# A change to a kernel

A Trainium2 kernel in Tile for eight cores. Each change is traced through the code before it is run; then its result is given, and at the end why.

## The inputs

From the reference program:

~~~python
D_MODEL = 1024
BATCH = 1
SEQ = 256
DEPTH = 1
PLE_DIM = 256
SGU_CHUNK = 128
SGU_GROUPS = 8
SGU_WIDTH = D_MODEL
SGU_GROUP_DIM = SGU_WIDTH // SGU_GROUPS
ATT_HEADS = 16
HEAD_DIM = 64
ATT_WIDTH = ATT_HEADS * HEAD_DIM
MOBA_BLOCK = 256
MOBA_TOPK = 3
Q_CHUNK = 64
REL_BUCKETS = 32
REL_MAX_DIST = 1024
D_FF = 4 * D_MODEL
EPS = 1e-6
SPLITS = (SGU_WIDTH, SGU_WIDTH, ATT_WIDTH, ATT_WIDTH, ATT_WIDTH, D_MODEL, D_MODEL)
IN_COLS = sum(SPLITS)
kernel_name = "hybrid_gmlp_moba_gated_block"
_gather_blocks = jax.vmap(jax.vmap(lambda blocks, idx: blocks[idx]))
_drawn_inputs = setup_float32
def setup_float32(seed: int = 0) -> dict:
    key = jax.random.key(0)
    ks = jax.random.split(key, 20)
    f32 = jnp.float32
    nrm = lambda k, shape, s: jax.random.normal(k, shape, f32) * s
    L = DEPTH
    return {
        "x": nrm(ks[0], (BATCH, SEQ, D_MODEL), 1.0),
        "p": nrm(ks[1], (DEPTH, BATCH, SEQ, PLE_DIM), 1.0),
        "norm_mix_g": 1.0 + nrm(ks[2], (L, D_MODEL), 0.05),
        "w_in": nrm(ks[3], (L, D_MODEL, IN_COLS), D_MODEL ** -0.5),
        "w_sgu_spatial": nrm(ks[4], (L, SGU_GROUPS, SGU_CHUNK, SGU_CHUNK), SGU_CHUNK ** -0.5),
        "b_sgu_spatial": 1.0 + nrm(ks[5], (L, SGU_GROUPS, SGU_CHUNK), 0.1),
        "ln_v_g": 1.0 + nrm(ks[6], (L, SGU_WIDTH), 0.05),
        "ln_v_b": nrm(ks[7], (L, SGU_WIDTH), 0.02),
        "rel_bias": nrm(ks[8], (REL_BUCKETS, ATT_HEADS), 0.5),
        "w_out": nrm(ks[9], (L, D_MODEL, D_MODEL), D_MODEL ** -0.5),
        "norm_ffn_g": 1.0 + nrm(ks[10], (L, D_MODEL), 0.05),
        "w_ff1": nrm(ks[11], (L, D_MODEL, D_FF), D_MODEL ** -0.5),
        "w_ff2": nrm(ks[12], (L, D_FF, D_MODEL), D_FF ** -0.5),
        "norm_ple_g": 1.0 + nrm(ks[13], (L, D_MODEL), 0.05),
        "w_ple_gate": nrm(ks[14], (L, D_MODEL, D_MODEL), D_MODEL ** -0.5),
        "w_ple_proj": nrm(ks[15], (L, PLE_DIM, D_MODEL), PLE_DIM ** -0.5),
        "norm_final_g": 1.0 + nrm(ks[16], (D_MODEL,), 0.05),
    }
def setup_float32(seed=0):
    import zlib
    import numpy as np
    out = dict(_drawn_inputs(seed))
    spreads = {}
    factors = {'ln_v_g': 4.606, 'ln_v_b': 8.0, 'norm_ple_g': 25.019}
    for name, (base, spread) in spreads.items():
        noise = np.random.default_rng([zlib.crc32(name.encode()), seed]).standard_normal(out[name].shape)
        drawn = base * np.exp(spread * noise) if base else spread * noise
        out[name] = __import__('jax').numpy.asarray(drawn.astype(out[name].dtype))
    for name, factor in factors.items():
        out[name] = (out[name] * factor).astype(out[name].dtype)
    return out
def setup_inputs():
    return {k: jnp.asarray(v).astype(jnp.bfloat16) for k, v in setup_float32(0).items()}
~~~

## The kernel

This version passes the check below. Lines that stand in the diff are not repeated here, as marked.

~~~python
import numpy as np
import ml_dtypes
import concourse.bass as bass
from concourse import mybir
BF = mybir.dt.bfloat16
F32 = mybir.dt.float32
ALU = mybir.AluOpType
ACTF = mybir.ActivationFunctionType
AX = mybir.AxisListType
G = [list(range(8))]
EPS = 1e-6
NEG = -1e30
CORES = ("core_a", "core_b", "hbm")
def input_shard_spec():
    return {
        "p": (None, None, CORES, None),
        "w_sgu_spatial": (None, CORES, None, None),
        "b_sgu_spatial": (None, CORES, None),
        "ln_v_g": (None, CORES),
        "ln_v_b": (None, CORES),
        "rel_bias": (None, CORES),
        "w_out": (None, None, CORES),
        "norm_ffn_g": (None, CORES),
        "w_ff1": (None, None, CORES),
        "w_ff2": (None, CORES, None),
    }
def bucket_of(n):
    if n < 16:
        return n
    nf = np.float32(n)
    v = np.log(nf / np.float32(16)) / np.float32(np.log(64.0)) * np.float32(16)
    return min(16 + int(v), 31)
def consts():
    oh = np.zeros((33, 384), np.float32)
    for m in range(384):
        d = 255 - m
        oh[bucket_of(d) if d >= 0 else 32, m] = 1
    sel = np.zeros((128, 64), np.float32)
    for b in range(2):
        for q in range(128):
            sel[q, b * 32 + b * 16 + q % 16] = 1
# ... lines 42 to 48 stand in the diff
    return oh, eye, cst, grp
def kernel(tc, ins, outs):
    nc = tc.nc
    out = outs[0]
    oh_np, eye_np, cst_np, grp_np = consts()
    bf = ml_dtypes.bfloat16
    oh_d = nc.inline_tensor(oh_np.astype(bf), name="onehot_c")
    eye_d = nc.inline_tensor(eye_np.astype(bf), name="eye_c")
    cst_d = nc.inline_tensor(cst_np.astype(bf), name="cst_c")
    grp_d = nc.inline_tensor(grp_np, name="grp_c")
# ... lines 59 to 65 stand in the diff
        def bcast(stream, out_ap, in_ap, **kw):
            with tc.collective(replica_groups=G, shared_outs=[out_ap], sems=1, stream=stream) as cc:
# ... lines 68 to 105 stand in the diff
        wd = {}
        for nm in ["v", "u", "q", "k", "va", "ga", "gb"]:
            s = names.index(nm)
            w[nm] = sb.tile([128, 8, 128], BF, name="w_" + nm)
            src = wsrc[s, :, :, bass.ds(pid, 1), :].rearrange("p k r c -> p k (r c)")
# ... lines 111 to 118 stand in the diff
                nc.sync.dma_start(out=bs[:], in_=ins["b_sgu_spatial"][0])
                nc.sync.dma_start(out=bb[:], in_=ins["ln_v_b"][0:1, :].to_broadcast((128, 128)))
        after(wd["k"], wd["v"])
        after(wd["va"], wd["u"])
        after(wd["ga"], wd["q"])
        after(wd["gb"], wd["k"])
        xo = sb.tile([128, 2, 128], BF, name="xo")
        d = nc.sync.dma_start(
            out=xo[:],
            in_=x0.rearrange("(b p) (r c) -> p b r c", p=128, r=8)[:, :, bass.ds(pid, 1), :].rearrange("p b r c -> p b (r c)"),
        )
        after(d, wd["va"])
        wo = sb.tile([128, 8, 128], BF, name="wo")
        dwo = nc.sync.dma_start(out=wo[:], in_=ins["w_out"][0].rearrange("(p k) n -> p k n", k=8))
        after(dwo, wd["va"])
        wf1 = sb.tile([128, 8, 512], BF, name="wf1")
        wf2 = sb.tile([128, 4, 1024], BF, name="wf2")
        wg = sb.tile([128, 8, 1024], BF, name="wg")
        wp = sb.tile([128, 2, 1024], BF, name="wp")
# ... lines 138 to 143 stand in the diff
        dwp = nc.sync.dma_start(out=wp[:], in_=ins["w_ple_proj"][0].rearrange("(k p) n -> p k n", p=128))
        dwg = [nc.sync.dma_start(out=wg[:, h:h + 1, :],
# ... lines 146 to 198 stand in the diff
        nc.vector.tensor_copy(u_sb[:], u_ps[0:2, 0:384])
        u_dr = dr.tile([2, 384], BF, name="u_dr")
        nc.gpsimd.dma_start(out=u_dr[:], in_=u_sb[:])
# ... lines 202 to 219 stand in the diff
                nc.tensor.matmul(t[:, 0:256], w[nm][:, k, :], hT[:, k, :], start=(k == 0), stop=(k == 7))
            return t
        def projN(nm):
            t = ps()
            for b in range(2):
                for k in range(8):
                    nc.tensor.matmul(t[:, b * 128:(b + 1) * 128], hT[:, k, b * 128:(b + 1) * 128], w[nm][:, k, :],
                                     start=(k == 0), stop=(k == 7))
            return t
        v_ps = projN("v")
        vg = sb.tile([128, 2, 128], F32, name="vg")
        nc.scalar.activation(vg[:].rearrange("p b c -> p (b c)"), v_ps[:, 0:256], ACTF.Gelu_apprx_tanh)
        st = sb.tile([128, 2, 6], F32, name="st")
        for b in range(2):
            nc.vector.bn_stats(st[:, b, :], vg[:, b, :])
        sta = sb.tile([128, 8, 12], F32, name="sta")
        bcast("e0", sta[:], st[:].rearrange("p b c -> p (b c)"), repeat="R p f -> S p R f")
# ... lines 237 to 316 stand in the diff
            after(d, img)
        mga = sb.tile([128, 8, 256], BF, name="mga")
        bcast("e1", mga[:], mg[:], repeat="R (a b) f -> S (R a) b f", sizes={"b": 8})
        x1_ps = ps()
# ... lines 321 to 326 stand in the diff
        xg = sb.tile([128, 256], BF, name="xg")
        ixg = nc.vector.tensor_scalar(xg[:], x1_ps[:, 0:256], vT2[:, 8:9], None, ALU.mult)
        for d in (df1[3], df2[0], df2[1], df2[2]):
            after(d, ixg)
        after(df2[3], df1[3])
        after(dwp, df2[0])
        after(dwg[0], df2[1])
        after(dwg[1], df2[2])
        after(dwg[2], df2[3])
        after(dwg[3], dwp)
        xr = sb.tile([128, 256], BF, name="xr")
        nc.scalar.activation(xr[:], x1_ps[:, 0:256], ACTF.Copy)
        xga = sb.tile([128, 8, 256], BF, name="xga")
# ... lines 340 to 345 stand in the diff
            for k in range(8):
                nc.tensor.matmul(f[:, 0:256], wf1[:, k, m * 128:(m + 1) * 128], xga[:, k, :],
                                 start=(k == 0), stop=(k == 7))
            r = sb.tile([128, 256], F32, name=f"r{m}")
            nc.scalar.activation(r[:], f[:, 0:256], ACTF.Relu)
            nc.vector.tensor_tensor(act[:, m, :, :].rearrange("p b (s a) -> p s b a", s=8),
                                    r[:].rearrange("p (s b a) -> p s b a", s=8, b=2),
                                    f[:, 0:256].rearrange("p (s b a) -> p s b a", s=8, b=2), ALU.mult)
# ... lines 354 to 369 stand in the diff
        x1t_ps = ps()
        for R in range(8):
            j = R // 2
            c0 = (R % 2) * 128
            nc.tensor.matmul(x1t_ps[32 * j:32 * j + 32, c0:c0 + 128], xra[:, R, :], ident[:], start=True, stop=True)
        x1t = sb.tile([128, 256], F32, name="x1t")
        nc.vector.tensor_copy(x1t[:], x1t_ps[:, 0:256])
        def meansq(name, src, scratch):
            s1 = sb.tile([128, 1], F32, name=name + "_s")
# ... lines 379 to 395 stand in the diff
                nc.tensor.matmul(pj_ps[32 * j:32 * j + 32, 0:256], pT2[:, kk, :], wp[:, kk, j * 256:(j + 1) * 256],
# ... lines 397 to 417 stand in the diff
        x2T = sb.tile([128, 2, 4, 32], BF, name="x2T")
        for c in range(2):
# ... lines 420 to 425 stand in the diff
                nc.tensor.matmul(g_ps[32 * j:32 * j + 32, 0:256], x2T[:, k % 2, k // 2, :],
                                 wg[:, k, j * 256:(j + 1) * 256], start=(k == 0), stop=(k == 7), skip_group_check=True)
        tg = sb.tile([128, 256], F32, name="tg")
        nc.scalar.activation(tg[:], g_ps[:, 0:256], ACTF.Tanh, scale=rs3h[:])
        gp = sb.tile([128, 256], F32, name="gp")
        nc.vector.scalar_tensor_tensor(gp[:], tg[:], 1.0, pj[:], ALU.add, ALU.mult)
# ... lines 432 to 444 stand in the diff
~~~

## The check

Each version is built for the chip and then run in the instruction-level simulator with its race detector on. The run must end, and the outputs must be finite and agree with the reference within bounds. A version can fail by a data race, a semaphore race, a deadlock, NaN or inf, wrong values, a read of memory that it has not written, or a refusal by the build. The simulator fills memory that was never written with NaN and refuses most reads of bytes that still belong to an earlier tile. Tile gives a tile its slot at its first write; tiles of one tag take their slots in the order in which the code first writes them, while other ready work may be reordered; a deadlock over slots is found when the kernel is built.

## Change 1, to the kernel above

~~~diff
--- before.py
+++ after.py
@@ -42,7 +42,7 @@
     grp = np.zeros((128, 128), np.float32)
     for i in range(128):
         for j in range(128):
-            grp[i, j] = 1.0 if i % 32 == j % 32 else 0.0
+            grp[i, j] = 1.0 / 1024 if i % 32 == j % 32 else 0.0
     eye = np.eye(128, dtype=np.float32)
     low = np.tril(np.ones((128, 128), np.float32))
     cst = np.concatenate([eye[:, ::-1], low, sel], axis=1)
@@ -59,7 +59,7 @@
     with (
         tc.sbuf_pool(name="sb", bufs=1) as sb,
         tc.tile_pool(name="dr", bufs=1, space=bass.MemoryType.DRAM) as dr,
-        tc.psum_pool(name="pp", bufs=8) as pp,
+        tc.psum_pool(name="pp", bufs=7) as pp,
     ):
         def ps(shape=(128, 512), dt=F32):
             return pp.tile(list(shape), dt, tag="ps", name="ps")
@@ -68,38 +68,42 @@
                 (recv,) = cc.sems
                 inc = cc.remote_dma_broadcast_einops(out_ap, in_ap, remote_sem=recv, **kw)
                 cc.wait_inc(recv, inc, acquire=[out_ap])
-        pid = nc.sync.partition_id()
         def after(dma, *insts):
             for i in insts:
                 tc.add_manual_dep(dma.ins, i.ins.name,
                                   mybir.DependencyInfo(mybir.DependencyClass.Sync, mybir.DependencyReason.DATA),
                                   reason="queue order")
         xs = sb.tile([128, 2, 1024], BF, name="xs")
-        x0 = ins["x"][0]
-        for b in range(2):
-            nc.scalar.dma_start(out=xs[:, b, :], in_=x0[b * 128:(b + 1) * 128, :])
         ident = sb.tile([128, 128], BF, name="ident")
-        nc.scalar.dma_start(out=ident[:], in_=eye_d[:, :])
         vec = sb.tile([32, 128], BF, name="vec")
-        nc.vector.memset(vec[:], 0.0)
         tab = sb.tile([33, 2], BF, name="tab")
-        nc.vector.memset(tab[32:33, :], NEG)
         oh = sb.tile([33, 384], BF, name="oh")
-        nc.gpsimd.dma_start(out=vec[0:8, :], in_=ins["norm_mix_g"][0].rearrange("(k p) -> k p", p=128))
-        nc.gpsimd.dma_start(out=tab[0:32, :], in_=ins["rel_bias"][:, :])
-        nc.gpsimd.dma_start(out=oh[:], in_=oh_d[:, :])
         cst = sb.tile([128, 320], BF, name="cst")
         jrev = cst[:, 0:128]
         low = cst[:, 128:256]
         sel = cst[:, 256:320].rearrange("p (a b) -> p a b", a=2)
         ws = sb.tile([128, 128], BF, name="ws")
         vec2 = sb.tile([32, 128], BF, name="vec2")
-        nc.vector.memset(vec2[:], 0.0)
         bs = sb.tile([1, 128], BF, name="bs")
         bb = sb.tile([128, 128], BF, name="bb")
         grp = sb.tile([128, 128], F32, name="grp")
         pw = sb.tile([32, 256], BF, name="pw")
         gf = sb.tile([128, 256], BF, name="gf")
+        dum = sb.tile([128, 512], BF, name="dum")
+        ones = sb.tile([1, 128], BF, name="ones")
+        nc.vector.memset(dum[:], 0.0)
+        nc.vector.memset(tab[32:33, :], NEG)
+        nc.vector.memset(vec[:], 0.0)
+        nc.vector.memset(vec2[:], 0.0)
+        nc.vector.memset(ones[:], 1.0)
+        x0 = ins["x"][0]
+        nc.sync.dma_start(out=tab[0:32, :], in_=ins["rel_bias"][:, :])
+        nc.scalar.dma_start(out=xs[:, 1, :], in_=x0[128:256, :])
+        nc.sync.dma_start(out=xs[:, 0, :], in_=x0[0:128, :])
+        nc.sync.dma_start(out=oh[:], in_=oh_d[:, :])
+        nc.scalar.dma_start(out=vec[0:8, :], in_=ins["norm_mix_g"][0].rearrange("(k p) -> k p", p=128))
+        nc.sync.dma_start(out=ident[:], in_=eye_d[:, :])
+        pid = nc.sync.partition_id()
         wsrc = ins["w_in"][0].rearrange("(k p) (s r c) -> s p k r c", p=128, s=7, r=8)
         w = {}
         names = ["u", "v", "q", "k", "va", "ga", "gb"]
@@ -111,8 +115,8 @@
             wd[nm] = nc.sync.dma_start(out=w[nm][:], in_=src)
             if nm == "u":
                 nc.sync.dma_start(out=cst[:], in_=cst_d[:, :])
+            if nm == "q":
                 nc.sync.dma_start(out=ws[:], in_=ins["w_sgu_spatial"][0, 0])
-            if nm == "q":
                 nc.sync.dma_start(out=vec2[0:8, :], in_=ins["norm_ple_g"][0].rearrange("(k p) -> k p", p=128))
                 nc.sync.dma_start(out=vec2[8:9, :], in_=ins["norm_ffn_g"][:, :])
                 nc.sync.dma_start(out=vec2[9:10, :], in_=ins["ln_v_g"][:, :])
@@ -138,6 +142,11 @@
         df1 = [nc.sync.dma_start(out=wf1[:, 2 * h:2 * h + 2, :],
                                  in_=ins["w_ff1"][0, h * 256:(h + 1) * 256, :].rearrange("(k p) n -> p k n", p=128))
                for h in range(4)]
+        nc.sync.dma_start(out=grp[:], in_=grp_d[:, :])
+        nc.sync.dma_start(out=pw[:], in_=ins["p"][0, 0])
+        for j in range(4):
+            nc.sync.dma_start(out=gf[32 * j:32 * j + 32, :],
+                              in_=ins["norm_final_g"][j * 256:(j + 1) * 256].unsqueeze(0).to_broadcast((32, 256)))
         df2 = [nc.sync.dma_start(out=wf2[:, h:h + 1, :],
                                  in_=ins["w_ff2"][0, h * 128:(h + 1) * 128, :].rearrange("(k p) n -> p k n", p=128))
                for h in range(4)]
@@ -146,53 +155,23 @@
                                  in_=ins["w_ple_gate"][0, h * 128:(h + 1) * 128, :].rearrange("(k p) n -> p k n", p=128))
                for h in range(8)]
         after(df1[0], wd["ga"])
-        nc.sync.dma_start(out=grp[:], in_=grp_d[:, :])
-        nc.sync.dma_start(out=pw[:], in_=ins["p"][0, 0])
-        for j in range(4):
-            nc.sync.dma_start(out=gf[32 * j:32 * j + 32, :],
-                              in_=ins["norm_final_g"][j * 256:(j + 1) * 256].unsqueeze(0).to_broadcast((32, 256)))
-        ones = sb.tile([1, 128], BF, name="ones")
-        nc.vector.memset(ones[:], 1.0)
+        dps = pp.tile([128, 512], F32, tag="dm", name="dm", bufs=1)
+        def warm(n):
+            for _ in range(n):
+                nc.tensor.matmul(dps[:], dum[:, 0:128], dum[:], start=True, stop=True)
         nh = sb.tile([128, 2], F32, name="nh")
         nc.vector.memset(nh[:], -0.5)
-        def rsqrt_of(name, ssum, n, scale):
+        eps = sb.tile([1, 128], F32, name="eps")
+        nc.vector.memset(eps[:], EPS)
+        one = sb.tile([1, 1], F32, name="one")
+        nc.vector.memset(one[:], 1.0)
+        def rsq(name, o, ms, n):
             t = sb.tile([128, n], F32, name=name + "_m")
-            nc.vector.tensor_scalar(t[:], ssum, scale, EPS, ALU.mult, ALU.add)
-            r = sb.tile([128, n], F32, name=name)
-            nc.gpsimd.tensor_tensor(r[:], t[:], nh[:, 0:n], ALU.pow)
-            return r
-        vt_ps = ps((128, 1024), BF)
-        nc.tensor.transpose(vt_ps[:, 0:32], vec[:], ident[0:32, 0:32])
-        vT = sb.tile([128, 32], F32, name="vT")
-        nc.vector.tensor_copy(vT[:], vt_ps[:, 0:32])
-        vt2_ps = ps((128, 1024), BF)
-        nc.tensor.transpose(vt2_ps[:, 0:32], vec2[:], ident[0:32, 0:32])
-        vT2 = sb.tile([128, 32], F32, name="vT2")
-        nc.vector.tensor_copy(vT2[:], vt2_ps[:, 0:32])
-        ssq = sb.tile([128, 2], F32, name="ssq")
-        junk = sb.tile([128, 1024], BF, name="junk")
-        junk2 = sb.tile([128, 1024], BF, name="junk2")
-        nc.scalar.activation(junk[:], xs[:, 0, :], ACTF.Square, accum_out=ssq[:, 0:1])
-        nc.vector.scalar_tensor_tensor(junk2[:], xs[:, 1, :], 1.0, xs[:, 1, :], ALU.mult, ALU.mult,
-                                       accum_out=ssq[:, 1:2])
-        rx = rsqrt_of("rx", ssq[:], 2, 1.0 / 1024)
-        xn = sb.tile([128, 2, 1024], BF, name="xn")
-        for b in range(2):
-            nc.vector.tensor_scalar(xn[:, b, :], xs[:, b, :], rx[:, b:b + 1], None, ALU.mult)
-        hT = sb.tile([128, 8, 256], BF, name="hT")
-        for q in range(4):
-            tp = ps((128, 1024), BF)
-            for i in range(2):
-                for b in range(2):
-                    k = 2 * q + i
-                    nc.tensor.transpose(tp[:, i * 256 + b * 128:i * 256 + b * 128 + 128],
-                                        xn[:, b, k * 128:(k + 1) * 128], ident[:])
-            for i in range(2):
-                k = 2 * q + i
-                if i == 0:
-                    nc.vector.tensor_scalar(hT[:, k, :], tp[:, i * 256:(i + 1) * 256], vT[:, k:k + 1], None, ALU.mult)
-                else:
-                    nc.scalar.activation(hT[:, k, :], tp[:, i * 256:(i + 1) * 256], ACTF.Copy, scale=vT[:, k:k + 1])
+            nc.vector.tensor_scalar(t[:], ms, EPS, None, ALU.add)
+            nc.gpsimd.tensor_tensor(o, t[:], nh[:, 0:n], ALU.pow)
+        gl = sb.tile([1, 1], F32, name="gl")
+        nc.scalar.activation(gl[:], ones[0:1, 0:1], ACTF.Gelu_apprx_tanh)
+        warm(7)
         u_ps = ps()
         nc.tensor.matmul(u_ps[0:2, 0:384], tab[:], oh[:], start=True, stop=True)
         u_sb = sb.tile([2, 384], BF, name="u_sb")
@@ -202,18 +181,38 @@
         hk = sb.tile([128, 2, 256], BF, name="hk")
         ud = u_dr[:]
         hank = bass.AP(tensor=ud.tensor, offset=ud.offset, ap=[[1, 128], [384, 2], [1, 256]])
+        warm(4)
+        ssq = [sb.tile([128, 1], F32, name=f"ssq{b}") for b in range(2)]
+        junk = sb.tile([128, 1024], BF, name="junk")
+        junk2 = sb.tile([128, 1024], BF, name="junk2")
+        nc.scalar.activation(junk[:], xs[:, 0, :], ACTF.Square, scale=1.0 / 32, accum_out=ssq[0][:])
+        nc.vector.scalar_tensor_tensor(junk2[:], xs[:, 1, :], 1.0 / 1024, xs[:, 1, :], ALU.mult, ALU.mult,
+                                       accum_out=ssq[1][:])
+        rx = [sb.tile([128, 1], F32, name=f"rx{b}") for b in range(2)]
+        for b in range(2):
+            rsq("rx", rx[b][:], ssq[b][:], 1)
         nc.gpsimd.dma_start(out=hk[:], in_=hank)
-        wsm = sb.tile([128, 128], BF, name="wsm")
-        nc.vector.tensor_tensor(wsm[:], ws[:], low, ALU.mult)
-        wt_ps = ps((128, 1024), BF)
-        nc.tensor.transpose(wt_ps[:, 0:128], wsm[:], ident[:])
-        wsT = sb.tile([128, 128], BF, name="wsT")
-        nc.vector.tensor_copy(wsT[:], wt_ps[:, 0:128])
-        p2_ps = ps()
-        nc.tensor.matmul(p2_ps[:, 0:128], bb[:], wsT[:], start=True, stop=False)
-        nc.tensor.matmul(p2_ps[:, 0:128], ones[:], bs[:], start=False, stop=True)
-        p2 = sb.tile([128, 128], F32, name="p2")
-        nc.vector.tensor_copy(p2[:], p2_ps[:, 0:128])
+        vt_ps = ps((128, 1024), BF)
+        nc.tensor.transpose(vt_ps[:, 0:32], vec[:], ident[0:32, 0:32])
+        xn = sb.tile([128, 2, 1024], BF, name="xn")
+        nc.vector.tensor_scalar(xn[:, 0, :], xs[:, 0, :], rx[0][:], None, ALU.mult)
+        vT = sb.tile([128, 32], F32, name="vT")
+        nc.vector.tensor_copy(vT[:], vt_ps[:, 0:32])
+        nc.vector.tensor_scalar(xn[:, 1, :], xs[:, 1, :], rx[1][:], None, ALU.mult)
+        hT = sb.tile([128, 8, 256], BF, name="hT")
+        warm(4)
+        for q in range(2):
+            tps = [ps((128, 1024), BF) for _ in range(4)]
+            for b in range(2):
+                for i in range(4):
+                    k = 4 * q + i
+                    nc.tensor.transpose(tps[i][:, b * 128:b * 128 + 128], xn[:, b, k * 128:(k + 1) * 128], ident[:])
+            for i in range(4):
+                k = 4 * q + i
+                if i % 2 == 0:
+                    nc.vector.tensor_scalar(hT[:, k, :], tps[i][:, 0:256], vT[:, k:k + 1], None, ALU.mult)
+                else:
+                    nc.scalar.activation(hT[:, k, :], tps[i][:, 0:256], ACTF.Copy, scale=vT[:, k:k + 1])
         def projT(nm):
             t = ps()
             for k in range(8):
@@ -237,80 +236,94 @@
         u_ps2 = projT("u")
         ug = sb.tile([128, 256], F32, name="ug")
         nc.scalar.activation(ug[:], u_ps2[:, 0:256], ACTF.Gelu_apprx_tanh)
+        ex = sb.tile([1, 1], F32, name="ex")
+        nc.scalar.activation(ex[:], ug[0:1, 0:1], ACTF.Exp)
         q_ps = projT("q")
         qT = sb.tile([128, 256], BF, name="qT")
-        nc.scalar.activation(qT[:], q_ps[:, 0:256], ACTF.Copy, scale=0.125)
+        nc.vector.tensor_scalar(qT[:], q_ps[:, 0:256], 0.125, None, ALU.mult)
+        wsm = sb.tile([128, 128], BF, name="wsm")
+        nc.vector.tensor_tensor(wsm[:], ws[:], low, ALU.mult)
+        wt_ps = ps((128, 1024), BF)
+        nc.tensor.transpose(wt_ps[:, 0:128], wsm[:], ident[:])
+        nc.tensor.transpose(wt_ps[:, 128:160], vec2[:], ident[0:32, 0:32])
+        wsT = sb.tile([128, 160], BF, name="wsT")
+        nc.vector.tensor_copy(wsT[:, 0:128], wt_ps[:, 0:128])
+        vT2 = sb.tile([128, 32], F32, name="vT2")
+        nc.vector.tensor_copy(vT2[:], wt_ps[:, 128:160])
         k_ps = projT("k")
         kT = sb.tile([128, 256], BF, name="kT")
         nc.vector.tensor_copy(kT[:], k_ps[:, 0:256])
-        P = []
+        p2_ps = ps()
+        nc.tensor.matmul(p2_ps[:, 0:128], bb[:], wsT[:, 0:128], start=True, stop=False)
+        nc.tensor.matmul(p2_ps[:, 0:128], ones[:], bs[:], start=False, stop=True)
+        p2 = sb.tile([128, 128], F32, name="p2")
+        nc.scalar.activation(p2[:], p2_ps[:, 0:128], ACTF.Copy)
         den = sb.tile([128, 4], F32, name="den")
         mx = sb.tile([128, 4], F32, name="mx")
-        for h in range(2):
-            r0 = 64 * h
-            e = sb.tile([128, 384], F32, name=f"e{h}")
-            pn = sb.tile([128, 384], BF, name=f"pn{h}")
-            for i, (c0, c1) in enumerate([(0, 128), (128, 384)]):
-                c = 2 * h + i
-                n = c1 - c0
-                s_ps = ps()
-                nc.tensor.matmul(s_ps[:, 0:n], qT[r0:r0 + 64, i * 128:(i + 1) * 128], kT[r0:r0 + 64, 0:n],
-                                 start=True, stop=False)
-                nc.tensor.matmul(s_ps[:, 0:n], jrev, hk[:, h, 256 - n:256] if i == 0 else hk[:, h, :], start=False, stop=True)
-                nc.vector.tensor_reduce(mx[:, c:c + 1], s_ps[:, 0:n], AX.X, ALU.max, negate=True)
-                nc.scalar.activation(e[:, c0:c1], s_ps[:, 0:n], ACTF.Exp, bias=mx[:, c:c + 1],
-                                     accum_out=den[:, c:c + 1])
-            P.append((e, pn))
         rden = sb.tile([128, 4], F32, name="rden")
-        for h in range(2):
-            e, pn = P[h]
-            nc.vector.reciprocal(rden[:, 2 * h:2 * h + 2], den[:, 2 * h:2 * h + 2])
-            for i, (c0, c1) in enumerate([(0, 128), (128, 384)]):
-                c = 2 * h + i
-                nc.vector.tensor_scalar(pn[:, c0:c1], e[:, c0:c1], rden[:, c:c + 1], None, ALU.mult)
+        e = sb.tile([128, 2, 384], BF, name="e")
+        pn = sb.tile([128, 2, 384], BF, name="pn")
+        cols = [(0, 128), (128, 384)]
+        for i, (c0, c1) in enumerate(cols):
+            n = c1 - c0
+            s_ps = ps()
+            for h in range(2):
+                r0 = 64 * h
+                o = s_ps[:, h * n:(h + 1) * n]
+                nc.tensor.matmul(o, jrev, hk[:, h, 256 - n:256], start=True, stop=False)
+                nc.tensor.matmul(o, qT[r0:r0 + 64, i * 128:(i + 1) * 128], kT[r0:r0 + 64, 0:n], start=False, stop=True)
+            nc.vector.tensor_reduce(mx[:, 2 * i:2 * i + 2], s_ps[:, 0:2 * n].rearrange("p (h n) -> p h n", h=2),
+                                    AX.X, ALU.max, negate=True)
+            for h in range(2):
+                nc.scalar.activation(e[:, h, c0:c1], s_ps[:, h * n:(h + 1) * n], ACTF.Exp,
+                                     bias=mx[:, 2 * i + h:2 * i + h + 1], accum_out=den[:, 2 * i + h:2 * i + h + 1])
+        mv = sb.tile([128, 2, 2], F32, name="mv")
+        for b in range(2):
+            nc.vector.bn_aggr(mv[:, b, :], sta[:, :, b * 6:(b + 1) * 6])
+        rv = sb.tile([128, 2], F32, name="rv")
+        rsq("rv", rv[:], mv[:, :, 1], 2)
         va_ps = projN("va")
         va = sb.tile([128, 2, 128], BF, name="va")
-        nc.scalar.activation(va[:].rearrange("p b c -> p (b c)"), va_ps[:, 0:256], ACTF.Copy)
-        y_ps = ps()
+        nc.scalar.activation(va[:].rearrange("p b c -> p (b c)"), va_ps[:, 0:256], ACTF.Copy, scale=0.5)
+        for i, (c0, c1) in enumerate(cols):
+            nc.vector.reciprocal(rden[:, 2 * i:2 * i + 2], den[:, 2 * i:2 * i + 2])
+            for h in range(2):
+                nc.vector.tensor_scalar(pn[:, h, c0:c1], e[:, h, c0:c1], rden[:, 2 * i + h:2 * i + h + 1], None, ALU.mult)
+        pT = []
         for h in range(2):
-            pn = P[h][1]
             t = ps((128, 1024), BF)
-            nc.tensor.transpose(t[:, 0:128], pn[:, 0:128], ident[:])
-            nc.tensor.transpose(t[:, 128:256], pn[:, 128:256], ident[:])
-            nc.tensor.transpose(t[:, 256:384], pn[:, 256:384], ident[:])
-            pT = sb.tile([128, 384], BF, name=f"pT{h}")
-            nc.scalar.activation(pT[:], t[:, 0:384], ACTF.Copy)
-            yo = y_ps[64 * h:64 * h + 64, :]
-            nc.tensor.matmul(yo[:, 0:256], va[:, 0, 64 * h:64 * h + 64], pT[:, 0:256], start=True, stop=False)
-            nc.tensor.matmul(yo[:, 128:256], va[:, 1, 64 * h:64 * h + 64], pT[:, 256:384], start=False, stop=True)
-        mv = sb.tile([128, 2, 2], F32, name="mv")
-        for b in range(2):
-            nc.vector.bn_aggr(mv[:, b, :], sta[:, :, b * 6:(b + 1) * 6])
-        rv = rsqrt_of("rv", mv[:, :, 1], 2, 1.0)
+            for z in range(3):
+                nc.tensor.transpose(t[:, z * 128:(z + 1) * 128], pn[:, h, z * 128:(z + 1) * 128], ident[:])
+            pt = sb.tile([128, 384], BF, name=f"pT{h}")
+            nc.scalar.activation(pt[:], t[:, 0:384], ACTF.Copy)
+            pT.append(pt)
         vh = sb.tile([128, 2, 128], BF, name="vh")
         for b in range(2):
             nc.vector.tensor_scalar(vh[:, b, :], vg[:, b, :], mv[:, b, 0:1], rv[:, b:b + 1], ALU.subtract, ALU.mult)
+        ga_ps = projT("ga")
+        ta = sb.tile([128, 256], F32, name="ta")
+        nc.scalar.activation(ta[:], ga_ps[:, 0:256], ACTF.Tanh, scale=0.5)
         m_ps = ps()
         for b in range(2):
-            nc.tensor.matmul(m_ps[:, b * 128:(b + 1) * 128], vh[:, b, :], wsT[:], start=True, stop=True)
+            nc.tensor.matmul(m_ps[:, b * 128:(b + 1) * 128], vh[:, b, :], wsT[:, 0:128], start=True, stop=True)
         mm = sb.tile([128, 2, 128], F32, name="mm")
         for b in range(2):
             nc.vector.scalar_tensor_tensor(mm[:, b, :], m_ps[:, b * 128:(b + 1) * 128], vT2[:, 9:10], p2[:],
                                            ALU.mult, ALU.add)
         ya = sb.tile([128, 256], F32, name="ya")
         nc.vector.scalar_tensor_tensor(ya[:], mm[:].rearrange("p b c -> p (b c)"), 0.5, ug[:], ALU.mult, ALU.mult)
-        ga_ps = projT("ga")
-        ta = sb.tile([128, 256], F32, name="ta")
-        nc.scalar.activation(ta[:], ga_ps[:, 0:256], ACTF.Tanh, scale=0.5)
+        y_ps = ps()
+        for h in range(2):
+            yo = y_ps[64 * h:64 * h + 64, :]
+            nc.tensor.matmul(yo[:, 0:256], va[:, 0, 64 * h:64 * h + 64], pT[h][:, 0:256], start=True, stop=False)
+            nc.tensor.matmul(yo[:, 128:256], va[:, 1, 64 * h:64 * h + 64], pT[h][:, 256:384], start=False, stop=True)
         aa = sb.tile([128, 256], F32, name="aa")
         nc.vector.scalar_tensor_tensor(aa[:], ta[:], 1.0, ya[:], ALU.add, ALU.mult)
         gb_ps = projT("gb")
         tb = sb.tile([128, 256], F32, name="tb")
         nc.scalar.activation(tb[:], gb_ps[:, 0:256], ACTF.Tanh, scale=0.5)
-        sgb = sb.tile([128, 256], F32, name="sgb")
-        nc.vector.tensor_scalar(sgb[:], tb[:], 0.5, 0.5, ALU.mult, ALU.add)
         bbm = sb.tile([128, 256], F32, name="bbm")
-        nc.vector.tensor_tensor(bbm[:], sgb[:], y_ps[:, 0:256], ALU.mult)
+        nc.vector.scalar_tensor_tensor(bbm[:], tb[:], 1.0, y_ps[:, 0:256], ALU.add, ALU.mult)
         mg = sb.tile([128, 256], BF, name="mg")
         img = nc.vector.tensor_tensor(mg[:], bbm[:], aa[:], ALU.add)
         for d in (df1[1], df1[2]):
@@ -321,6 +334,7 @@
         for b in range(2):
             nc.tensor.matmul(x1_ps[:, b * 128:(b + 1) * 128], xo[:, b, :], ident[:], start=(b == 0), stop=False,
                              skip_group_check=True)
+        warm(14)
         for k in range(8):
             nc.tensor.matmul(x1_ps[:, 0:256], wo[:, k, :], mga[:, k, :], start=False, stop=(k == 7),
                              skip_group_check=True)
@@ -340,6 +354,12 @@
         bcast("e2", xga[:], xg[:], repeat="R p f -> S p R f")
         xra = sb.tile([128, 8, 32], BF, name="xra")
         bcast("e2b", xra[:], xr[:].rearrange("p (s t) -> p s t", s=8), rearrange="R P S F -> S P R F")
+        pt_ps = ps((128, 1024), BF)
+        for kk in range(2):
+            nc.tensor.transpose(pt_ps[:, kk * 32:(kk + 1) * 32], pw[:, kk * 128:(kk + 1) * 128], ident[0:32, 0:32])
+        pT2 = sb.tile([128, 2, 32], BF, name="pT2")
+        nc.vector.tensor_copy(pT2[:].rearrange("p a b -> p (a b)"), pt_ps[:, 0:64])
+        warm(13)
         act = sb.tile([128, 4, 2, 128], BF, name="act")
         for m in range(4):
             f = ps()
@@ -354,16 +374,16 @@
         r3 = []
         for n in range(2):
             f2 = sb.tile([128, 2, 512], BF, name=f"f2_{n}")
-            for b in range(2):
-                f = ps()
-                for m in range(4):
-                    nc.tensor.matmul(f[:], act[:, m, b, :], wf2[:, m, n * 512:(n + 1) * 512], start=(m == 0), stop=(m == 3))
-                if b == 0:
-                    i2 = nc.vector.tensor_copy(f2[:, b, :], f[:])
-                    for d in dwg[4 + 2 * n:6 + 2 * n]:
-                        after(d, i2)
-                else:
-                    nc.scalar.activation(f2[:, b, :], f[:], ACTF.Copy)
+            fs = [ps(), ps()]
+            for mr in ((0, 1, 2), (3,)):
+                for b in range(2):
+                    for m in mr:
+                        nc.tensor.matmul(fs[b][:], act[:, m, b, :], wf2[:, m, n * 512:(n + 1) * 512],
+                                         start=(m == 0), stop=(m == 3))
+            i2 = nc.vector.tensor_copy(f2[:, 0, :], fs[0][:])
+            for d in dwg[4 + 2 * n:6 + 2 * n]:
+                after(d, i2)
+            nc.scalar.activation(f2[:, 1, :], fs[1][:], ACTF.Copy)
             rr = sb.tile([128, 2, 512], BF, name=f"r3_{n}")
             bcast(f"e3_{n}", rr[:], f2[:], rearrange="R (S a) b c -> S (R a) b c")
             r3.append(rr)
@@ -379,17 +399,16 @@
             nc.scalar.activation(scratch[:, 0:256], src[:], ACTF.Square, accum_out=s1[:])
             sp = ps()
             nc.tensor.matmul(sp[:, 0:1], grp[:], s1[:], start=True, stop=True)
-            t = sb.tile([128, 1], F32, name=name + "_t")
-            nc.vector.tensor_scalar(t[:], sp[:, 0:1], 1.0 / 1024, EPS, ALU.mult, ALU.add)
-            return t
+            return sp[:, 0:1]
+        def rsqrt(name, ms):
+            r = sb.tile([128, 1], F32, name=name)
+            rsq(name, r[:], ms, 1)
+            return r
         ms1 = meansq("ms1", x1t, junk)
         r1 = sb.tile([128, 1], F32, name="r1")
-        nc.vector.reciprocal(r1[:], ms1[:])
-        pt_ps = ps((128, 1024), BF)
-        for kk in range(2):
-            nc.tensor.transpose(pt_ps[:, kk * 32:(kk + 1) * 32], pw[:, kk * 128:(kk + 1) * 128], ident[0:32, 0:32])
-        pT2 = sb.tile([128, 2, 32], BF, name="pT2")
-        nc.vector.tensor_copy(pT2[:].rearrange("p a b -> p (a b)"), pt_ps[:, 0:64])
+        t1 = sb.tile([128, 1], F32, name="t1")
+        nc.vector.tensor_scalar(t1[:], ms1, EPS, None, ALU.add)
+        nc.vector.reciprocal(r1[:], t1[:])
         pj_ps = ps()
         for kk in range(2):
             for j in range(4):
@@ -397,21 +416,18 @@
                                  start=(kk == 0), stop=(kk == 1), skip_group_check=True)
         pj = sb.tile([128, 256], F32, name="pj")
         nc.vector.tensor_scalar(pj[:], pj_ps[:, 0:256], 0.5, None, ALU.mult)
+        warm(10)
         ff_ps = ps()
         for j in range(4):
             n, c0 = j // 2, (j % 2) * 256
             for b in range(2):
                 nc.tensor.matmul(ff_ps[32 * j:32 * j + 32, 0:256], sel[:, b, :], r3[n][:, b, c0:c0 + 256],
                                  start=(b == 0), stop=(b == 1), skip_group_check=True)
+        x2b = sb.tile([128, 256], BF, name="x2b")
+        nc.vector.scalar_tensor_tensor(x2b[:], ff_ps[:, 0:256], r1[:], x1t[:], ALU.mult, ALU.add)
         x2 = sb.tile([128, 256], F32, name="x2")
         nc.vector.scalar_tensor_tensor(x2[:], ff_ps[:, 0:256], r1[:], x1t[:], ALU.mult, ALU.add)
-        x2b = sb.tile([128, 256], BF, name="x2b")
-        nc.vector.tensor_copy(x2b[:], x2[:])
-        ms2 = meansq("ms2", x2, junk2)
-        rs3 = sb.tile([128, 1], F32, name="rs3")
-        nc.gpsimd.tensor_tensor(rs3[:], ms2[:], nh[:, 0:1], ALU.pow)
-        rs3h = sb.tile([128, 1], F32, name="rs3h")
-        nc.vector.tensor_scalar(rs3h[:], rs3[:], 0.5, None, ALU.mult)
+        warm(2)
         t2_ps = ps((128, 1024), BF)
         for c in range(2):
             nc.tensor.transpose(t2_ps[:, c * 128:(c + 1) * 128], x2b[:, c * 128:(c + 1) * 128], ident[:])
@@ -420,6 +436,10 @@
             g3 = vT2[:, 0:8].rearrange("p (j c) -> p c j", c=2)[:, c, :].unsqueeze(2).to_broadcast((128, 4, 32))
             nc.vector.tensor_tensor(x2T[:, c, :, :], t2_ps[:, c * 128:(c + 1) * 128].rearrange("p (j t) -> p j t", j=4),
                                     g3, ALU.mult)
+        ms2 = meansq("ms2", x2b, junk2)
+        rs3 = rsqrt("rs3", ms2)
+        rs3h = sb.tile([128, 1], F32, name="rs3h")
+        nc.vector.tensor_scalar(rs3h[:], rs3[:], 0.5, None, ALU.mult)
         g_ps = ps()
         for k in range(8):
             for j in range(4):
@@ -432,13 +452,14 @@
         x3 = sb.tile([128, 256], F32, name="x3")
         nc.vector.tensor_tensor(x3[:], gp[:], x2[:], ALU.add)
         ms3 = meansq("ms3", x3, junk)
-        rs4 = sb.tile([128, 1], F32, name="rs4")
-        nc.gpsimd.tensor_tensor(rs4[:], ms3[:], nh[:, 0:1], ALU.pow)
+        rs4 = rsqrt("rs4", ms3)
         o = sb.tile([128, 256], BF, name="o")
         nc.vector.scalar_tensor_tensor(o[:], x3[:], rs4[:], gf[:], ALU.mult, ALU.mult)
         oa = sb.tile([128, 8, 256], BF, name="oa")
-        bcast("e4", oa[:], o[:], repeat="R p f -> S p R f")
-        for j in range(4):
-            eng = nc.sync if j % 2 == 0 else nc.scalar
-            eng.dma_start(out=out[0][:, j * 256:(j + 1) * 256].rearrange("(r t) c -> t r c", t=32),
-                          in_=oa[32 * j:32 * j + 32, :, :])
+        for z in range(2):
+            sl = slice(64 * z, 64 * z + 64)
+            bcast(f"e4_{z}", oa[sl, :, :], o[sl, :], repeat="R p f -> S p R f")
+            for j in (2 * z, 2 * z + 1):
+                eng = nc.sync if j % 2 == 0 else nc.scalar
+                eng.dma_start(out=out[0][:, j * 256:(j + 1) * 256].rearrange("(r t) c -> t r c", t=32),
+                              in_=oa[32 * j:32 * j + 32, :, :])
~~~

### Trace

**1. Hunks in order.**
- `grp` entries become 1/1024.
- `ps` pool goes 8 → 7 banks; tag `dm` takes one.
- Early loads move between queues; `dum` is added, `ones` and the memsets move up; `pid` is read later.
- `ws` loads in the `q` branch.
- `grp`, `pw`, `gf` loads go behind `df1`.
- `warm`, `eps`, `one`, `rsq`, `gl` are added; the norm is split per block (`ssq`, `rx`); `tps` holds four tiles.
- `wt_ps` holds two transposes; `wsT` has 160 columns.
- Attention: one `s_ps` for both heads, `e`/`pn` bf16, `mx`/`den` indexed 2i+h, `va` halved.
- `pt_ps` moves up; `fs` are two banks; `x2b` is computed directly; `ms2` comes from `x2b`.
- The final broadcast is split into `e4_0`, `e4_1`.

**2. PSUM space.** `ps` tiles are 512 F32 or 1024 BF, 2 KiB each. 7 + 1 = 8 banks, exactly the Trainium skill's PSUM count. `dps` is written by `start=True, stop=True` matmuls over `dum`, which the vector memset fills. Nothing reads `dps`.

**3. Slots.** Could seven slots lock? For q=0 the four `tps` are live with at most `u_ps` and `vt_ps`: six. Each `tps[i]` is released by its `hT` write, which needs `vT`; `vT` needs only `vt_ps`, written earlier. For q=1 the tiles that find no free slot wait for releases by earlier readers. In attention, `y_ps` is live with `gb_ps`, and `tb` needs only `gb_ps`. In the tail, `fs` is two tiles, each freed by its copy into `f2`. No cycle appears.

**4. Shared names in `sb`, bufs=1.** `rsq("rx", ...)` twice creates `rx_m`. The second write waits for the first `pow`, which needs only the first `t` and `nh`. `ssq0/ssq1` and `rx0/rx1` have different names. Old `e0` and `e1` were both live under one variable, so the given name distinguishes slots. No deadlock.

**5. Early data.** `tab[32:33]` is memset and rows 0..31 loaded; `vec` is memset, then rows 0..7 loaded, an overlap Tile orders. `xs` halves come from two queues and cover both blocks. `ident` is loaded. `vec2` is fully memset, with rows 0..9 loaded over it. `cst` still loads at `u`. `gl` reads the memset `ones`; `ex` reads `ug`. Every read has a writer.

**6. Norm values.** Block 0: (x/32)² summed is Σx²/1024. Block 1: (x·1/1024)·x gives the same. `rsq` adds EPS on VectorE and applies `pow` with `nh` = -0.5 on GpSimd. `rv` uses `mv[:, :, 1]`, scale 1 as before. `grp` with 1/1024 replaces the later scale, so `ms1`, `ms2`, `ms3` are means. Does GpSimd read PSUM, now that `meansq` returns `sp[:, 0:1]`? In `rsq` only `nc.vector.tensor_scalar(t[:], ms, ...)` reads it; `pow` reads SBUF `t`. Legal.

**7. Sync-queue order.** `pw`, `grp`, `gf` follow `df1[3]`, which waits for `ixg`. Does `ixg` need any of them? It needs `x1_ps` and `vT2[:, 8:9]`, from `vec2`. No. The `pt_ps` transposes come after `xg` in the code. Even a strictly ordered queue closes no loop there.

**8. Weights and transposes.** `wt_ps` columns 0..127 take `wsm`, 128..159 take `vec2`; unit-step even bf16 runs, so each element lands at its address. `wsT[:, 0:128]` is written and only that part is read. `vT2` is written before `mm`, `xg` and `g3` use it.

**9. Scores.** i=0: n=128, `o` is columns 0..127 and 128..255, `hk[:, h, 128:256]`. i=1: n=256, columns 0..255 and 256..511, `hk[:, h, 0:256]`; exactly one bank. `mx` gets columns 2i, 2i+1 through a [128,2,n] reduce; `Exp` and `den` use 2i+h and `rden` follows. `pn[:, h, z*128:...]` gives the same three blocks as before, and `pT[h]` feeds the same `y_ps` products.

**10. Two groups in one bank.** For h=1, `matmul(o, jrev, hk..., start=True)` clears the whole bank's bits. Does that destroy head 0? In code order head 0's second matmul has already accumulated, and clearing bits leaves data. If the h=1 bias matmul moved ahead of head 0's `qT`/`kT` matmul, head 0 would lose its bias. The bias operands may well be ready before `kT`, so the question is real. Tile's dependency tracking works at bank level within a tensor, and two TensorE instructions get queue order there, described as sufficient except across row tiles. That keeps the code's order in `s_ps`.

**11. Row tiles.** Head 0 contracts over partitions 0..63, head 1 over 64..127, now into one bank; formerly each had its own tile. The Trainium skill's PSUM page warns that different row tiles of one tiling mode must not write one bank × quadrant at once. Between the two stands head 1's bias matmul, `jrev` over all 128 rows, in the same bank. It occupies both row groups, and the TensorE page says matmuls start and finish in program order. So the two half-height matmuls are not adjacent; a full-height one separates them. A 64-row matmul next to a 128-row `jrev` one in one bank occurred already in the old order. The collision therefore has no overlapping pair, though the margin rests on that separator.

**12. Gates.** Old: (0.5·tb+0.5)·y. New: (tb+1)·(0.5y), since `va` is scaled 0.5. Equal. `bbm` has one PSUM input. `e` in bf16 is normalised by an F32 sum; a small rounding change only.

**13. FFN.** `fs[0]`, `fs[1]` are separate banks, so interleaving m=0,1,2 across b and then m=3 mixes no groups. Each has start at m=0 and stop at m=3. `i2` remains the DVE copy and `dwg[4..7]` hang on it for n=0,1. `dwg` is used only by the last gate, so no loop.

**14. Tail.** `x2b` and `x2` use the same operands, one of them in PSUM. `ms2` from the bf16 copy differs by rounding. `t1` reads PSUM on VectorE; `r1` is its reciprocal. `junk` reuse is ordered by Tile.

**15. Output.** z=0 sends rows 0..63 of `o` into `oa[0:64]` with its own stream and semaphore; j=0,1 read rows 0..63. z=1: rows 64..127, j=2,3. Does any output DMA read rows the other broadcast writes? The ranges 32j..32j+32 stay inside each half. Each `cc.wait_inc` names its own `acquire` slice. The internals of the collective call are not printed, including any limit on streams.

**16. Weighing.** No certain fault emerged. The riskiest new access is the pair of row tiles and groups in one `s_ps`, closed by the intervening full-height `jrev` matmul and TensorE's program order. The partial-tile broadcast is the second, with disjoint rows and separate semaphores. A bank conflict or lost bias at `s_ps` would be the first failure if one exists. The forecast is a pass.

Verdict before the run: it passes the check (chance of passing: 75 in 100).

### Result

The version failed with a data race.

~~~text
concourse.bass_interp.WorkerRaceCondition: Worker process crashed during simulation: 1 (exit code 1), 2 (exit code 1), 3 (exit code 1), 4 (exit code 1), 5 (exit code 1), 6 (exit code 1), 7 (exit code 1), 8 (exit code 1)
Worker 1 raised bass_rust.PsumBankConflict: PSUM bank conflict (core 0): PE WRITE(ps_350) and the earlier PE WRITE(ps_350) both use PSUM bank 2, partitions 0-31, and nothing orders them: the earlier instruction is PE instruction #236 and engine PE is only synchronized with PE instructions through #216. PSUM collision: two Tensor Engine matmuls from different row tiles (stationary operands at SBUF partitions 0 and 64, tiling mode 64x128) write the same PSUM bank quadrant (partitions 0-127 and 0-127) without ordering. The PE array runs different row tiles of one tiling mode concurrently; on trn2 [cut]
Prior Instruction I-352 :  PE Matmult wait:S[DVE_88]>=26 out=[dt.float32@ps_350_set:[[512, 128], [1, 128]]] in=[dt.bfloat16@kT_338_set:[[256, 64], [1, 128]], dt.bfloat16@qT_318_set:[[256, 64], [1, 128]]] start_tensor_calc=False stop_tensor_calc=True tile_size=(64, 128) tile_position=(0, 0) ldweights=False  layer=timed_kernel
Current Instruction I-354 :  PE Matmult out=[dt.float32@ps_350_set+128:[[512, 128], [1, 128]]] in=[dt.bfloat16@kT_338_set+16384:[[256, 64], [1, 128]], dt.bfloat16@qT_318_set+16384:[[256, 64], [1, 128]]] start_tensor_calc=False stop_tensor_calc=True tile_size=(64, 128) tile_position=(64, 0) ldweights=False  update:S[PE_88]+=10 layer=timed_kernel
Prior Instruction Traceback:
File "kernel.py", line 274, in kernel
nc.tensor.matmul(o, qT[r0:r0 + 64, i * 128:(i + 1) * 128], kT[r0:r0 + 64, 0:n], start=False, stop=True)
~~~

## Trying a fix

The message names I-352 and I-354, PE writes of ps_350 in bank 2. I-352 is head 0's 64-row `qT`/`kT` matmul for i=0, at row tile 0. I-354 is head 1's at row tile 64, 128 columns further on. The prior one is PE #236, and PE is synchronized only through #216. The message is cut after "on trn2". The change moved `s_ps = ps()` outside the head loop, so both row tiles share a bank. Step 11 saw the pair but took head 1's `jrev` matmul between them for an ordering; queue order and Tile's tracking do not supply one. The pass i=1 repeats the pair. A repair needs a bank per row tile, with a per-head maximum. At the other printed shared banks, such as `y_ps` and `g_ps`, contraction is full height and only column tiles differ.

~~~diff
--- before.py
+++ after.py
@@ -267,15 +267,13 @@
         for i, (c0, c1) in enumerate(cols):
             n = c1 - c0
-            s_ps = ps()
             for h in range(2):
+                c = 2 * i + h
+                s_ps = ps()
                 r0 = 64 * h
-                o = s_ps[:, h * n:(h + 1) * n]
+                o = s_ps[:, 0:n]
                 nc.tensor.matmul(o, jrev, hk[:, h, 256 - n:256], start=True, stop=False)
                 nc.tensor.matmul(o, qT[r0:r0 + 64, i * 128:(i + 1) * 128], kT[r0:r0 + 64, 0:n], start=False, stop=True)
-            nc.vector.tensor_reduce(mx[:, 2 * i:2 * i + 2], s_ps[:, 0:2 * n].rearrange("p (h n) -> p h n", h=2),
-                                    AX.X, ALU.max, negate=True)
-            for h in range(2):
-                nc.scalar.activation(e[:, h, c0:c1], s_ps[:, h * n:(h + 1) * n], ACTF.Exp,
-                                     bias=mx[:, 2 * i + h:2 * i + h + 1], accum_out=den[:, 2 * i + h:2 * i + h + 1])
+                nc.vector.tensor_reduce(mx[:, c:c + 1], o, AX.X, ALU.max, negate=True)
+                nc.scalar.activation(e[:, h, c0:c1], o, ACTF.Exp, bias=mx[:, c:c + 1], accum_out=den[:, c:c + 1])
         mv = sb.tile([128, 2, 2], F32, name="mv")
         for b in range(2):
~~~

Each row tile now writes its own PSUM tile, and two live tiles never share a bank. Four score tiles rotate through seven slots, each freed by its own maximum and exponential, so no slot cycle is seen. Columns 2i+h of `mx` and `den` keep their meaning, and the total stays eight banks. The run stopped early, so the split output broadcast and the later rounding changes remain untested; they carry most of the remaining risk. Chance of passing: 80 in 100.

The patched version passed the check.

The run confirms that the patched version passes the check, the split output broadcast included; it was not run on a chip. The patch cures the fault: no PSUM tile takes writes from both row tiles. It gives up the shared score bank and the joint maximum. The try's "A repair needs a bank per row tile" is too strict, since a real wait between the two writes would also satisfy the rule. The try's "contraction is full height" is false for `wt_ps`, `p2_ps` and `pt_ps`: `vec2` and `pw` contract 32 rows and `ones` one, all from partition 0, so no second row tile appears there.

## Why change 1 failed

The rule is in the message and in the Trainium skill's PSUM page: different row tiles of one tiling mode may not write one bank × quadrant at once, and software must synchronise them. The passing kernel called `s_ps = ps()` inside the head loop, giving each head its own tile.

The hazard is real on a chip: the PSUM page records error 1004 for two such writes that overlap. Whether this pair overlaps there, with the full-height `jrev` matmul between, was not measured.

The trace in hindsight. Step 11 reached the right place and closed it wrongly: "The collision therefore has no overlapping pair". The TensorE page gives the program order that it leaned on and yet describes row tiles running concurrently, some 4 ns apart; the PSUM page asks for synchronisation. Step 10 had already written that queue order is sufficient "except across row tiles", and step 11 did not apply that exception to the pair. `r0 = 64 * h` with one `s_ps` outside the head loop showed the hazard before any run. Step 10's question about two groups in one bank no longer arises in the patched version, where each head's scores have their own tile.

Step 11's appeal to the old order, a 64-row matmul beside a 128-row `jrev` in one bank, concerned different tiling modes, while the reported rule is about two row tiles of one mode. Step 16 then named this access as the riskiest and still called it closed by program order.

To carry over. When a change merges per-head PSUM tiles into one bank, check whether the heads' operands start at different partitions: two partial-height matmuls from different row tiles of one tiling mode that write the same bank and quadrant need a real wait or an explicit drain between them (separate banks are one way to avoid such a pair), and a full-height matmul between them does not count as one for the detector.
